# A change to a kernel

A Trainium2 kernel in raw Bass for eight cores. Each change is traced through the code before it is run; then its result is given, and at the end why.

## The inputs

From the reference program:

~~~python
D_MODEL = 1024
BATCH = 1
SEQ = 1024
DEPTH = 1
CHUNK = 64
N_MIXERS = 2
N_FOX = (DEPTH + N_MIXERS - 1) // N_MIXERS
N_S5 = DEPTH // N_MIXERS
FOX_HEADS = 16
FOX_HEAD_DIM = 64
FOX_WIDTH = FOX_HEADS * FOX_HEAD_DIM
Q_BLOCK = 128
FORGET_BIAS_INIT = 2.0
S5_WIDTH = D_MODEL
S5_GROUP = 16
S5_GROUPS = S5_WIDTH // S5_GROUP
S5_STATE = 64
DT_MIN = 1e-3
DT_MAX = 1e-1
PLE_DIM = 256
RMS_EPS = 1e-6
NEG_INF = -1e30
kernel_name = "fox_s5_interleaved_sandwich_ple"
~~~

The reference program's inputs, by name, type and shape, before any split over the cores:

~~~text
x: float32 [1, 1024, 1024]
p: float32 [1, 1, 1024, 256]
ln_pre: float32 [1, 1024]
ln_post: float32 [1, 1024]
fox_w_in: float32 [1, 1024, 4112]
fox_b_f: float32 [1, 16]
fox_w_out: float32 [1, 1024, 1024]
s5_w_in: float32 [0, 1024, 2048]
s5_lambda_re: float32 [0, 64, 64]
s5_lambda_im: float32 [0, 64, 64]
s5_log_dt: float32 [0, 64]
s5_b_re: float32 [0, 64, 64, 16]
s5_b_im: float32 [0, 64, 64, 16]
s5_c_re: float32 [0, 64, 16, 64]
s5_c_im: float32 [0, 64, 16, 64]
s5_d: float32 [0, 1024]
s5_w_glu: float32 [0, 1024, 1024]
s5_b_glu: float32 [0, 1024]
s5_w_out: float32 [0, 1024, 1024]
ple_w_proj: float32 [1, 256, 1024]
ple_w_gate: float32 [1, 1024, 1024]
ple_b_gate: float32 [1, 1024]
~~~

## The kernel

This version passes the check below. Parts that the changes do not touch are left out, as marked.

~~~python
from contextlib import ExitStack
import numpy as np
import concourse.bass as bass
from concourse import mybir
from concourse.alu_op_type import AluOpType as ALU
F32 = mybir.dt.float32
F32R = mybir.dt.float32r
ACT = mybir.ActivationFunctionType
CORES = 8
P = 128
D = 1024
T = 1024
KT = D // P
TT = T // P
HEADS = 16
HD = 64
PAIRS = HEADS // 2
OWN = P // CORES
PLE = 256
PK = PLE // P
EPS = 1e-6
NEG = -1e30
BIG = 3e38
HALF = 512
SCALE = HD ** -0.5
MMS = 3
S_HALF = (0, 0, 1)
M_HALF = (0, 1, 0)
CHUNK_HEADS = (5, 5, 6)
HEAD_AT = (0, 5, 10)
CHUNKS = len(CHUNK_HEADS)
CHUNK_W = [n * HD + (HEADS if c == 0 else 0) for c, n in enumerate(CHUNK_HEADS)]
FIRST_COLS, LATER_COLS = slice(0, CHUNK_W[0]), slice(CHUNK_W[0], 2 * CHUNK_W[0])
FIRST_PARTS = (slice(0, 2 * P), slice(2 * P, 4 * P), slice(4 * P, T))
WARM_UP = (13, 5)
FIRST_AT = tuple(part.start // P for part in FIRST_PARTS)
STAGES = 4
BLOCK = 32
ROW_AT = 2 * (TT + 1)
KK = KT // 2
EARLY_END = 2 * KK - 1
UNITS = ([("V", c, i) for c in range(CHUNKS) for i in range(KK)]
         + [(kind, h, i) for kind, h in (("Q", 0), ("Q", 1), ("Z", 0)) for i in range(KK)]
         + [("K", 0, 0)] + [("Z", 1, i) for i in range(KK)]
         + [("K", 1, 0), ("K", 2, 0), ("E", 1, 0), ("K", 3, 0), ("Y", 0, 0), ("K", 4, 0), ("Y", 0, 1), ("K", 5, 0),
            ("K", 6, 0), ("Y", 0, 2), ("K", 7, 0), ("Y", 1, 0), ("Y", 1, 1), ("Y", 1, 2), ("Y", 0, 3), ("Y", 1, 3), ("E", 0, 0)]
         + [("G", h, i) for h in range(2) for i in range(KK)])
UNIT = {u: n for n, u in enumerate(UNITS)}
FIRST_K = UNIT["K", 1, 0]
def unit_width(u):
    kind, c, _ = UNITS[u]
    return 2 * CHUNK_W[c] if kind == "V" else D
FIRST_Q = UNIT["Q", 0, 0]
SPLIT_AT = (["A", "B", "kt1", "pt", "vs"] * len(UNITS))[:FIRST_K]
SPLIT_AT += ["A", "B", "xqt", "A", "w01", "B", "vc0", "A", "B", "vc1", "A", "vc2", "B", "kt0", "A", "x0", "er"]
SPLIT_AT += [f"x{n}" for n in range(1, KT)] + ["w01"]
RAW_AT = [u % 3 if u < FIRST_Q else (0, 1, 2, "lp", "cb")[(u - FIRST_Q) % 5] if u < FIRST_K else 2 if u == FIRST_K
          else "in " + SPLIT_AT[u] for u in range(len(UNITS))]
def prior(places, u):
    before = [w for w in range(u) if places[w] == places[u]]
    return before[-1] if before else None
LO_DVE = [(kind == "V" and n < 2) or (u < FIRST_K and kind in "QZK" and u % 3 != 0)
          or (kind, n, i) in (("E", 0, 0), ("G", 1, 2), ("G", 1, 3)) for u, (kind, n, i) in enumerate(UNITS)]
def valid(kt):
    return P - OWN * kt
TURN_BANK = ((0, 1, 5), (2, 3, 4, 6, 7))
TURN_W = sum(valid(k) for k in TURN_BANK[0])
TURN_AT = {k: (b, sum(valid(j) for j in ks[:i])) for b, ks in enumerate(TURN_BANK) for i, k in enumerate(ks)}
SB, A_BANK, B_BANK = 0, 7, 3
TB = [4] * (HEADS - 1) + [2]
OB = [6] * (HEADS - 1) + [0]
OT = 6
Q_BANK, Z_BANK = (2, 4), (5, 6)
Y_BANK, E_BANK, G_BANK, X1_BANK = (7, 1), (2, 3), (0, 4, 7), (5, 6, 1, 5)
FINISH = (slice(0, HALF), slice(HALF, HALF + HALF // 2), slice(HALF + HALF // 2, D))
QUARTERS = 4
FILL = ([("K", p, h, k) for p in range(PAIRS) for h in range(2) for k in range(KT)]
        + [("Y", 0, h, k) for h in range(2) for k in range(KT - 2)])
LEAD = 4
def order():
    out, at = [], 0
    def fill(n):
        nonlocal at
        for f in FILL[at:at + n]:
            out.append(("fill", *f))
            if f[0] == "K" and f[3] == KT - 1:
                out.append(("k_drain", f[1], f[2]))
        at += n
    def split(*units):
        out.extend(("split", UNIT[u]) for u in units)
    def load(*units):
        out.extend(("load", UNIT[u]) for u in units)
    split(*(("Q", 1, i) for i in range(KK)))
# ... lines 94 to 99 left out
    fill(KT)
    split(("K", 1, 0))
    fill(KT)
    out += [("group", "Z", 1, k) for k in range(KT)] + [("z_gate", 1)]
    out += [("v_split", 0)]
    fill(LEAD)
    early = ([("E", 1, 0)], [("Y", 0, 0)], [("Y", 0, 1)], [], [("Y", 0, 2)], [],
             [("Y", 1, 0), ("Y", 1, 1), ("Y", 1, 2)])
    for pr in range(PAIRS - 1):
        h0, h1 = 2 * pr, 2 * pr + 1
        units = ([("K", pr + 2, 0)] if pr + 2 < PAIRS else []) + early[pr]
        load(*units)
        out += [("logits", pr), ("v_split", h1), ("reduce", pr, 0), ("exp", pr, 0)]
        if pr:
            out += [("o_sum", h0 - 1), ("gate", h0 - 1)]
        out += [("reduce", pr, 1), ("exp", pr, 1), ("bias", pr + 1)]
        fill(4)
        if pr:
            out += [("gate_turn", pr - 1), ("gate_split", pr - 1)]
        fill(1)
        out += [("turn", h0), ("turn_split", h0)]
        split(*units[:2])
        fill(3)
        out += [("weigh", h0), ("fold", h0), ("turn", h1), ("turn_split", h1)]
        out += [("v_split", h1 + 1), ("mask", pr + 1, 0), ("mask", pr + 1, 1)]
        fill(3)
        out += [("o_sum", h0), ("gate", h0)]
        fill(3)
        out += [("weigh", h1), ("fold", h1)]
        fill(2)
        split(*units[2:])
    pr, h0, h1 = PAIRS - 1, HEADS - 2, HEADS - 1
    load(("Y", 0, 3), ("Y", 1, 3), ("E", 0, 0))
    out += [("late_load", 0)]
    load(*(("G", 0, i) for i in range(KK - 1)))
    out += [("late_load", 1)]
    load(("G", 0, KK - 1))
    out += [("late_load", 2)]
    load(*(("G", 1, i) for i in range(KK)))
    out += [("logits", pr), ("v_split", h1)]
    split(("Y", 0, 3), ("Y", 1, 3))
    out += [("reduce", pr, 0), ("exp", pr, 0), ("o_sum", h0 - 1), ("gate", h0 - 1), ("reduce", pr, 1), ("exp", pr, 1)]
    fill(4)
    out += [("gate_turn", pr - 1), ("gate_split", pr - 1)]
    out += [("turn", h0), ("turn_split", h0), ("turn", h1), ("turn_split", h1)]
    fill(1)
    out += [("weigh", h0), ("fold", h0), ("weigh", h1), ("fold", h1)]
    out += [("hi", UNIT["E", 0, 0]), ("p_hi",)]
    split(("G", 0, 0), ("G", 0, 1))
    fill(1)
    out += [("o_sum", h0), ("gate", h0), ("o_sum", h1), ("gate", h1)]
    out += [("p_lo",), ("lo", UNIT["E", 0, 0]), ("root_table",)]
    fill(2)
    out += [("gate_turn", pr), ("gate_split", pr)]
    split(("G", 0, 2))
    out += [("bias_split",)]
    out += [("fill", "Y", 0, n, KT - 2) for n in range(2)] + [("fill", "Y", 0, n, KT - 1) for n in range(2)]
    out += [("post_norm",), ("hi", UNIT["G", 0, 3])] + [("fill", "E", 0, n, k) for k in range(PK) for n in range(2)]
    out += [("x1_sum", 0), ("x1_turn", 0), ("x1_sum", 1), ("x1_turn", 1), ("lo", UNIT["G", 0, 3])]
    out += [("gate_bias", n) for n in range(len(FINISH))]
    for q in range(QUARTERS):
        out += [("x1_split", q)]
        if q + 2 < QUARTERS:
            out += [("x1_sum", q + 2)]
        out += [("group", "G", 0, 2 * q + k) for k in range(2)]
        if q + 2 < QUARTERS:
            out += [("x1_turn", q + 2)]
        if q:
            split(("G", 1, q - 1))
    split(("G", 1, KK - 1))
    out += [("sigmoid_table",), ("finish", 0)]
    for part in (1, 2):
        out += [("group", "G", part, k) for k in range(KT)] + [("finish", part)]
    return out
ORDER = order()
def build(nc, x_t, x_n, xq, xq_t, p_t, mask, w_units, f_bias, g_pre, g_post, b_gate, scratch, rstd_row, out):
    with ExitStack() as ctx:
        def sb(name, shape, dt):
            return ctx.enter_context(nc.sbuf_tensor(name, shape, dt))
        def sem(name):
            return ctx.enter_context(nc.semaphore(name))
        vs = sb("vs", [P, 2, TT, 2, HD], F32R)
        qt = sb("qt", [P, 2, PAIRS, P], F32R)
        cb = sb("cb", [P, 2, T], F32)
        mask_sb = sb("mask_sb", [P, T], F32)
        pt = sb("pt", [P, 2, 2, 2 * TURN_W], F32R)
        sz = sb("sz", [P, D], F32)
        kw = sb("kw", [P, HALF], F32)
        ident = sb("ident", [P, P], F32)
        fold_ident = sb("fold_ident", [P, HD], F32)
        ones = sb("ones", [P, P], F32)
        ones_r = sb("ones_r", [1, P], F32R)
        fl = sb("fl", [P, TT, HEADS], F32)
        oz = sb("oz", [P, P], F32)
# ... lines 194 to 202 left out
        def shared(name, shape):
            with nc.sbuf_tensor(name, shape, F32) as first:
                pass
            return first, sb(name + "_split", shape, F32R)
        xh_raw, xh = shared("xh", [P, KT, T])
        xl_raw, xl = shared("xl", [P, KT, T])
        kt_raw, kt_ = shared("kt_", [P, 2, 2, T])
        xqt_raw, xqt = shared("xqt", [P, 2, KT, P])
        wsp_raw, wsp = shared("wsp", [P, 2, 2, D])
        v, v_w = shared("v", [P, TT, D])
        wraw, wraw_w = shared("wraw", [P, 3, D])
        lp, lp_w = shared("lp", [P, 2, T])
        rstd_b, rstd_w = shared("rstd_b", [P, T])
        ps = ctx.enter_context(nc.psum_tensor("ps", [P, 8, HALF], F32))
        def f32(ap):
            return ap.bitcast(F32)
        def half(n):
            return slice(n * HALF, (n + 1) * HALF)
        def halves(ap):
            return ap[:, 0], ap[:, 1]
        def v_cols(pr):
            return v_w[:, :, pr * P:(pr + 1) * P]
        split_place = {f"x{k}": halves((xh, xl)[k // 4][:, k % 4 * 2:k % 4 * 2 + 2]) for k in range(KT)}
        split_place |= {"xqt": halves(xqt[:].rearrange("p s k q -> p s (k q)")), "A": halves(wsp[:, 0]), "B": halves(wsp[:, 1]),
                        "kt0": halves(kt_[:, 0]), "kt1": halves(kt_[:, 1]),
                        "vs": halves(vs[:].rearrange("p a t h d -> p (a t h d)").rearrange("p (h n) -> p h n", h=2)),
                        "pt": halves(pt[:].rearrange("p a b n -> p (a b n)")[:, 0:2 * D].rearrange("p (h n) -> p h n", h=2))}
        split_place |= {f"vc{n}": (v_cols(2 * n), v_cols(2 * n + 1)) for n in range(3)}
        split_place |= {"w01": (wraw_w[:, 0], wraw_w[:, 1]), "er": (wraw_w[:, 2], rstd_w[:])}
        place_raw = {f"x{k}": (xh_raw, xl_raw)[k // 4][:, k % 4 * 2 + 1] for k in range(KT)}
        place_raw |= {"xqt": xqt_raw[:, 1].rearrange("p k q -> p (k q)"), "A": wsp_raw[:, 0, 1], "B": wsp_raw[:, 1, 1],
                      "kt0": kt_raw[:, 0, 1], "w01": wraw[:, 1], "er": rstd_b[:]}
        place_raw |= {f"vc{n}": v[:, :, (2 * n + 1) * P:(2 * n + 2) * P] for n in range(3)}
        raw_place = {0: wraw[:, 0], 1: wraw[:, 1], 2: wraw[:, 2], "lp": lp[:, 1], "cb": cb[:, 1]}
        def w_split(u, h):
            ap = split_place[SPLIT_AT[u]][h]
            return ap if len(ap.shape) == 3 else ap[:, 0:unit_width(u)]
        def w_cols(u, h, at, n):
            ap = split_place[SPLIT_AT[u]][h]
            return ap[:, at // P:(at + n) // P] if len(ap.shape) == 3 else ap[:, at:at + n]
        def w_raw(u):
            return raw_place[RAW_AT[u]][:, 0:unit_width(u)] if RAW_AT[u] in raw_place else place_raw[SPLIT_AT[u]]
        x_rows = (lp[:, 0], lp[:, 1], cb[:, 0], cb[:, 1])
        gate_work = (lp[0:HEADS, 0], lp[0:HEADS, 1], cb[0:HEADS, 0], cb[0:HEADS, 1])
        xq_raw, xq_first, q_nat = sz, rstd_b, lp[:, 0]
        p_raw, p_sp = kw[:, 0:PLE], kt_[:, 1, :, 0:PLE].rearrange("p s (k n) -> p s k n", k=PK)
        x1, yg, work = v[:, 2], v[:, 3], v[:, 4]
        xq_last, g_post_b, b_row = mask_sb, cb[:, 1], cb[0:1, 0]
        b_sp = (lp_w[0:1, 0], lp_w[0:1, 1])
        x_in = [sem(f"x_in{k}") for k in range(KT)]
        w_in = {r: sem(f"w_in_{r}".replace(" ", "_")) for r in dict.fromkeys(RAW_AT)}
        cb_in = [sem(f"cb_in{r}") for r in range(2)]
        (g_pre_in, bf_in, xq_in, xq_t_in, p_in, mask_in, gates_out, xq_last_in, g_post_in, b_in, out_done) = map(sem, (
            "g_pre_in", "bf_in", "xq_in", "xq_t_in", "p_in", "mask_in", "gates_out", "xq_last_in", "g_post_in", "b_in",
            "out_done"))
# ... lines 258 to 267 left out
        (q_ready, q_copied, q_turned, qt_hi, qt_lo, z_ready, z_sig, z_gated, p_hi, p_lo) = map(
            sem, ("q_ready", "q_copied", "q_turned", "qt_hi", "qt_lo", "z_ready",
                  "z_sig", "z_gated", "p_hi", "p_lo"))
        (k_ready, k_whole, k_hi, k_lo, cb_masked, logits_ready, logits_set, probs_set, turned, pt_hi, pt_lo) = map(sem, (
            "k_ready", "k_whole", "k_hi", "k_lo", "cb_masked", "logits_ready", "logits_set", "probs_set", "turned",
            "pt_hi", "pt_lo"))
        (vs_hi, vs_lo, pv_done, folded, rinv_set, o_summed, oz_set, oz_turned, oz_hi, oz_lo) = map(sem, (
            "vs_hi", "vs_lo", "pv_done", "folded", "rinv_set", "o_summed", "oz_set", "oz_turned", "oz_hi", "oz_lo"))
# ... lines 276 to 281 left out
        def lo_done(u):
            return (w_lo_dve if LO_DVE[u] else w_lo_pool), sum(LO_DVE[w] == LO_DVE[u] for w in range(u + 1))
        def loaded(u):
            return w_in[RAW_AT[u]], 16 * sum(RAW_AT[w] == RAW_AT[u] for w in range(u + 1))
        def used(u):
            kind, n, i = UNITS[u]
            if kind == "K":
                return k_ready, 2 * n + 2
            if kind == "E" and n == PK - 1:
                return ple_ready, 2
            if kind != "E" and i == KK - 1:
                return (v_ready, (n + 1) * TT) if kind == "V" else ({"Q": q_ready, "Z": z_ready, "Y": y_ready, "G": g_ready}[kind], n + 1)
            inner = [w for w in range(u + 1) if UNITS[w][0] == "E" and UNITS[w][1] < PK - 1
                     or UNITS[w][0] not in "KE" and UNITS[w][2] < KK - 1]
            return w_used, len(inner)
        @block.sync
        def _(sp):
            def place_free(u):
                kind, n, i = UNITS[u]
                if kind == "K":
                    sp.wait_ge(*used(prior(SPLIT_AT, u)))
                elif SPLIT_AT[u] == "xqt":
                    sp.wait_ge(z_ready, 2)
# ... lines 305 to 307 left out
                elif SPLIT_AT[u] == "w01":
                    sp.wait_ge(*used(UNIT["Y", 0, 0]))
                elif SPLIT_AT[u][:2] == "vc":
                    sp.wait_ge(vs_lo, 4 * int(SPLIT_AT[u][2]) + 4)
                elif SPLIT_AT[u] == "B":
                    sp.wait_ge(k_ready, 2 * PAIRS - 2)
                elif SPLIT_AT[u] == "kt0":
                    sp.wait_ge(logits_ready, HEADS - 2)
                elif SPLIT_AT[u] == "er":
                    sp.wait_ge(*lo_done(FIRST_K))
                    sp.wait_ge(k_whole, 2 * PAIRS)
                else:
                    sp.wait_ge(k_ready, 2 * PAIRS)
            def load_unit(u):
                before = prior(RAW_AT, u)
                if RAW_AT[u] not in raw_place:
                    place_free(u)
                elif before is not None:
                    sp.wait_ge(*lo_done(before))
                elif RAW_AT[u] in ("lp", "cb"):
                    sp.wait_ge(gate_dve, 6)
                raw, unit = w_raw(u), w_units[u, :, 0:unit_width(u)]
                if len(raw.shape) == 3:
                    unit = unit.rearrange("p (t n) -> p t n", t=TT)
                sp.dma_start(raw, unit).then_inc(w_in[RAW_AT[u]], 16)
            def load_bias(pr):
                for r in range(2):
                    if pr:
                        sp.wait_ge(logits_set, 2 * pr - 1 + r)
                    elif r == 1:
                        sp.wait_ge(*lo_done(max(u for u in range(FIRST_K) if RAW_AT[u] == "cb")))
                    sp.dma_start(cb[:, r], scratch[2 * pr + r:2 * pr + r + 1, :].to_broadcast([P, T])).then_inc(cb_in[r], 16)
            def load_rows(t):
                if t >= STAGES:
                    sp.wait_ge(squares, t - STAGES + 1)
                sp.dma_start(x_rows[t % STAGES], x_n[t]).then_inc(row_in[t % STAGES], 16)
# ... lines 344 to 380 left out
            for what, *a in ORDER:
# ... lines 382 to 385 left out
                if what == "late_load" and a[0] == 0:
                    sp.wait_ge(k_lo, 2 * PAIRS)
                    sp.dma_start(p_raw.rearrange("p (k n) -> p k n", k=PK), p_t).then_inc(p_in, 16)
                if what == "late_load" and a[0] == 1:
                    sp.wait_ge(cb_masked, HEADS)
                    sp.dma_start(xq_last[:], xq).then_inc(xq_last_in, 16)
                if what == "late_load" and a[0] == 2:
                    sp.wait_ge(logits_set, HEADS - 1)
                    sp.dma_start(b_row, b_gate).then_inc(b_in, 16)
                    sp.wait_ge(logits_set, HEADS)
                    sp.dma_start(g_post_b, g_post.to_broadcast([P, D])).then_inc(g_post_in, 16)
            for n, part in enumerate(FINISH):
                sp.wait_ge(g_add, n + 1)
                sp.dma_start(out[:, part], yg[:, part]).then_inc(out_done, 16)
            sp.wait_ge(out_done, 16 * len(FINISH))
        @block.gpsimd
        def _(pool):
            tt = nc.gpsimd.tensor_tensor
            def split_lo(u):
                if not LO_DVE[u]:
                    pool.wait_ge(w_hi, u + 1)
                    tt(w_split(u, 1), w_raw(u), f32(w_split(u, 0)), ALU.subtract).then_inc(w_lo_pool, 1)
            nc.gpsimd.memset(ident[:], 0.0).then_inc(zeros_set, 1)
            nc.gpsimd.memset(fold_ident[:], 0.0).then_inc(zeros_set, 1)
            nc.gpsimd.memset(ones[:], 1.0).then_inc(const_set, 1)
            pool.wait_ge(zeros_set, 2)
            nc.gpsimd.affine_select(out=ident[:], in_=ident[:], compare_op=ALU.not_equal, fill=1.0, base=0,
                                    pattern=[[-1, P]], channel_multiplier=1).then_inc(const_set, 1)
            for r in range(2):
                pool.wait_ge(const_set, r + 2)
                nc.gpsimd.affine_select(out=fold_ident[:], in_=fold_ident[:], compare_op=ALU.not_equal, fill=1.0,
                                        base=-HD * r, pattern=[[-1, HD]], channel_multiplier=1).then_inc(const_set, 1)
            for u in range(FIRST_Q + KK):
                split_lo(u)
            for what, *a in ORDER:
                if what in ("split", "lo"):
                    if a[0] == UNIT["G", 0, KK - 1]:
                        pool.wait_ge(x1_set, 2)
                    split_lo(a[0])
                elif what == "mask":
                    pr, r = a
                    if pr == 0 and r == 0:
                        pool.wait_ge(mask_in, 16)
                    pool.wait_ge(cb_in[r], 16 * (pr + 1))
                    tt(cb[:, r], cb[:, r], mask_sb[:], ALU.add).then_inc(cb_masked, 1)
                elif what == "v_split":
                    h = a[0]
                    pool.wait_ge(vs_hi, h + 1)
                    tt(vs[:, h % 2, :, 1, :], v[:, :, h * HD:(h + 1) * HD], f32(vs[:, h % 2, :, 0, :]),
                       ALU.subtract).then_inc(vs_lo, 1)
        @block.tensor
        def _(pe):
            mm = nc.tensor.matmul
            turn = nc.tensor.transpose
            def v_chunk(c, tiles):
                w = CHUNK_W[c]
                for k in range(KT):
# ... lines 443 to 445 left out
                    if c == 0 and k < 2:
                        pe.wait_ge(*(lo_done(0) if k else (w0_lo, 1)))
                    elif k % 2 == 0:
                        pe.wait_ge(*lo_done(u))
# ... lines 450 to 478 left out
            def group(kind, n, h, k):
# ... lines 480 to 492 left out
                if kind == "K" and first and h == 0 and n:
                    pe.wait_ge(k_whole, 2 * n - 1)
                if kind == "K" and first and h == 1 and n:
                    pe.wait_ge(logits_set, 2 * n)
                if kind == "Y" and first:
                    if h == 0:
                        pe.wait_ge(k_whole, 2 * PAIRS - 1)
                    else:
                        pe.wait_ge(logits_set, HEADS - 1)
                if kind == "Y":
                    pe.wait_ge(oz_lo, k + 1)
                if kind == "E" and first:
                    pe.wait_ge(p_lo, 1)
                    pe.wait_ge(pt_lo, HEADS)
                if kind == "G":
                    pe.wait_ge(x1_lo, k // 2 + 1)
                for e in range(MMS):
                    s, m = S_HALF[e], M_HALF[e]
                    if kind == "K":
                        lhs, rhs = w_split(u, s)[:, k * P:(k + 1) * P], (xh, xl)[m][:, k, half(h)]
                    elif kind == "E":
                        lhs, rhs = p_sp[:, s, k], w_split(u, m)[:, half(h)]
                    else:
                        part = FINISH[h] if kind == "G" else slice(0, HALF)
                        n_cols = part.stop - part.start
                        lhs, rhs = (qt if kind == "Y" else xqt)[:, s, k], w_cols(u, m, k % 2 * HALF + part.start % HALF, n_cols)
                    to = ps[:, bank, 0:n_cols if kind in "QZYG" else HALF]
                    if len(rhs.shape) == 3:
# ... lines 521 to 527 left out
            for what, *a in ORDER:
# ... lines 529 to 567 left out
                elif what == "weigh":
                    h = a[0]
                    pe.wait_ge(pt_lo, h + 1)
                    pe.wait_ge(vs_lo, h + 1)
                    if h == HEADS - 1:
                        pe.wait_ge(logits_set, HEADS)
# ... lines 574 to 591 left out
                    pe.wait_ge(oz_set, 2 * pr + 2)
                    turn(ps[:, OT, 3 * P:4 * P], oz[:], ident[:]).then_inc(oz_turned, 1)
                elif what == "gate_bias":
                    n = a[0]
                    pe.wait_ge(b_lo, 1)
                    pe.wait_ge(*((oz_set, HEADS), (pt_lo, HEADS - 1), (y_scaled, 1))[n])
                    part = FINISH[n]
                    for h in range(2):
                        mm(ps[:, G_BANK[n], 0:part.stop - part.start], ones_r[:], b_sp[h][:, part], start=(h == 0), stop=False)
                elif what == "x1_turn":
                    n = a[0]
                    pe.wait_ge(x1_set, n + 1)
                    pe.wait_ge(*((oz_lo, PAIRS), (oz_lo, PAIRS), (y_scaled, 2), (x1_lo, 1))[n])
                    for i in range(2):
                        m = turn(ps[:, X1_BANK[n], i * P:(i + 1) * P], x1[:, (2 * n + i) * P:(2 * n + i + 1) * P], ident[:])
                    m.then_inc(x1_turned, 1)
        @block.scalar
        def _(act):
            A = nc.scalar.activation
            def split_hi(u):
                act.wait_ge(*loaded(u))
                if u <= FIRST_K and prior(SPLIT_AT, u) is not None:
                    act.wait_ge(*used(prior(SPLIT_AT, u)))
                A(w_split(u, 0), w_raw(u), ACT.Copy).then_inc(w_hi, 1)
            def load_table(func):
                A(idle[:], ones[:, 0:1], func)
# ... lines 618 to 626 left out
            act.wait_ge(*loaded(0))
            A(w_split(0, 0)[:, LATER_COLS], w_raw(0)[:, LATER_COLS], ACT.Copy).then_inc(w_hi, 1)
            for k in range(1, KT):
                act.wait_ge(x_in[k], 16)
# ... lines 631 to 633 left out
            def square_rows(t):
                act.wait_ge(row_in[t % STAGES], 16 * (t // STAGES + 1))
                A(x_rows[t % STAGES], x_rows[t % STAGES], ACT.Square, accum_out=col[:, 0, t:t + 1]).then_inc(squares, 1)
# ... lines 637 to 640 left out
            for c in range(CHUNKS):
# ... lines 642 to 653 left out
                if c == 0:
# ... lines 655 to 660 left out
                    act.wait_ge(xq_scaled, 1)
                    A(xqt[:, 0].rearrange("p k n -> p (k n)"), xq_raw[:], ACT.Copy).then_inc(xqt_hi, 1)
                    act.wait_ge(col_dve, 1)
                    A(col[:, 3], col[:, 1], ACT.Sqrt).then_inc(col_act, 1)
# ... lines 665 to 671 left out
            for what, *a in ORDER:
                if what in ("split", "hi"):
                    split_hi(a[0])
                elif what == "q_drain":
# ... lines 676 to 678 left out
                    act.wait_ge(q_ready, n + 1)
                    A(q_nat[:, half(n)], ps[:, Q_BANK[n]], ACT.Copy, scale=col[:, 2, TT:TT + 1]).then_inc(q_copied, 1)
                elif what == "q_split":
                    for n in range(2):
                        act.wait_ge(q_turned, n + 1)
                        A(qt[:, 0, 4 * n:4 * n + 4].rearrange("p i q -> p (i q)"), ps[:, n], ACT.Copy).then_inc(qt_hi, 1)
                elif what == "z_gate":
                    n = a[0]
                    act.wait_ge(z_ready, n + 1)
                    A(sz[:, half(n)], ps[:, Z_BANK[n]], ACT.Sigmoid, scale=col[:, 2, TT:TT + 1]).then_inc(z_sig, 1)
                elif what == "p_hi":
                    act.wait_ge(p_in, 16)
                    act.wait_ge(logits_ready, HEADS)
                    A(p_sp[:, 0].rearrange("p k n -> p (k n)"), p_raw, ACT.Copy).then_inc(p_hi, 1)
                elif what == "bias_split":
                    act.wait_ge(b_in, 16)
                    act.wait_ge(turned, HEADS)
                    A(ones_r[:], ones[0:1], ACT.Copy).then_inc(b_hi, 1)
                    A(b_sp[0], b_row, ACT.Copy).then_inc(b_hi, 1)
                elif what == "k_drain":
                    pr, n = a
                    act.wait_ge(k_whole, 2 * pr + n + 1)
                    A(kt_[:, pr % 2, 0, half(n)], kw[:], ACT.Copy).then_inc(k_hi, 1)
                elif what == "v_split":
                    h = a[0]
# ... lines 704 to 710 left out
                elif what == "exp":
                    pr, r = a
                    h = 2 * pr + r
                    act.wait_ge(logits_set, h + 1)
                    A(lp[:, r], lp[:, r], ACT.Exp, scale=-1.0, bias=nmax[:, h:h + 1], accum_out=rsum[:, h:h + 1]).then_inc(probs_set, 1)
                elif what in ("root_table", "sigmoid_table"):
                    load_table(ACT.Sqrt if what == "root_table" else ACT.Sigmoid)
# ... lines 718 to 727 left out
                elif what == "post_norm":
                    for n in range(2):
                        act.wait_ge(y_ready, n + 1)
                        A(work[:, half(n)], ps[:, Y_BANK[n]], ACT.Square, scale=D ** -0.5, accum_out=ycol[:, n:n + 1]).then_inc(y_squared, 1)
                    act.wait_ge(ycol_dve, 1)
                    A(ycol[:, 3:4], ycol[:, 2:3], ACT.Sqrt).then_inc(ycol_act, 1)
                elif what == "x1_split":
                    n = a[0]
                    act.wait_ge(x1_turned, n + 1)
                    A(xqt[:, 0, 2 * n:2 * n + 2].rearrange("p k q -> p (k q)"), ps[:, X1_BANK[n], 0:2 * P], ACT.Copy).then_inc(x1_hi, 1)
                elif what == "finish":
                    n = a[0]
# ... lines 740 to 743 left out
        def _(dve):
            tt, ts, stt = nc.vector.tensor_tensor, nc.vector.tensor_scalar, nc.vector.scalar_tensor_tensor
            def split_lo(u):
                if LO_DVE[u]:
                    dve.wait_ge(w_hi, u + 1)
                    tt(w_split(u, 1), w_raw(u), f32(w_split(u, 0)), ALU.subtract).then_inc(w_lo_dve, 1)
            def refine(mean, work_, factor, result, done, count, act_done):
                dve.wait_ge(act_done, 1)
                nc.vector.reciprocal(factor, work_).then_inc(done, 1)
                dve.wait_ge(done, count + 1)
                tt(work_, factor, factor, ALU.mult).then_inc(done, 1)
                dve.wait_ge(done, count + 2)
                tt(work_, work_, mean, ALU.mult).then_inc(done, 1)
                dve.wait_ge(done, count + 3)
                ts(work_, work_, -0.5, 1.5, ALU.mult, ALU.add).then_inc(done, 1)
                dve.wait_ge(done, count + 4)
                tt(result, factor, work_, ALU.mult).then_inc(done, 1)
                dve.wait_ge(done, count + 5)
            def x_rest(k, tokens, done):
                stt(out=xl[:, k, tokens], in0=v[:, k, tokens], scalar=g_pre_sb[:, k:k + 1], in1=f32(xh[:, k, tokens]),
                    op0=ALU.mult, op1=ALU.subtract).then_inc(done, 1)
            def first_lo(cols, hi, lo):
                dve.wait_ge(hi, 1)
                tt(w_split(0, 1)[:, cols], w_raw(0)[:, cols], f32(w_split(0, 0)[:, cols]), ALU.subtract).then_inc(lo, 1)
            dve.wait_ge(w0_in, 16)
            nc.vector.tensor_copy(w_split(0, 0)[:, FIRST_COLS], w_raw(0)[:, FIRST_COLS]).then_inc(w0_hi, 1)
            first_lo(FIRST_COLS, w0_hi, w0_lo)
            dve.wait_ge(g_pre_in, 16)
# ... lines 772 to 782 left out
            for c in range(CHUNKS):
# ... lines 784 to 786 left out
                if c == 1:
# ... lines 788 to 790 left out
                    v0 = v[:, :, 0:CHUNK_HEADS[0] * HD]
                    tt(fl[:], fl[:], rstd[:, :, None].to_broadcast([P, TT, HEADS]), ALU.mult).then_inc(v_scaled, 1)
                    tt(v0, v0, rstd[:, :, None].to_broadcast([P, TT, CHUNK_HEADS[0] * HD]), ALU.mult).then_inc(v_scaled, 1)
                for t in range(1, TT, 2):
                    dve.wait_ge(v_ready, c * TT + t + 1)
                    scale = col[:, 2, t:t + 1] if c else 1.0
                    if c == 0:
                        ts(fl[:, t, :], ps[:, t, w:w + HEADS], 1.0, None, ALU.mult)
                    ts(v[:, t, at:at + w], ps[:, t, 0:w], scale, None, ALU.mult).then_inc(v_used_dve, 1)
                if c == 0:
                    for u in range(EARLY_END, 2 * KK):
                        split_lo(u)
                    dve.wait_ge(xq_t_in, 16)
                    xq3 = xq_raw[:].rearrange("p (k n) -> p k n", k=KT)
                    tt(xq3, xq3, g_pre_sb[:, :, None].to_broadcast([P, KT, P]), ALU.mult).then_inc(xq_scaled, 1)
                    dve.wait_ge(xqt_hi, 1)
                    tt(xqt[:, 1].rearrange("p k n -> p (k n)"), xq_raw[:], f32(xqt[:, 0].rearrange("p k n -> p (k n)")),
                       ALU.subtract).then_inc(xqt_lo, 1)
                    dve.wait_ge(squares, TT)
                    dve.wait_ge(xq_squared, 1)
                    ts(col[:, 1], col[:, 0], 1.0 / D, EPS, ALU.mult, ALU.add).then_inc(col_dve, 1)
                    refine(col[:, 1], col[:, 3], col[:, 2], col[:, 2], col_dve, 1, col_act)
                    nc.vector.transpose(kw[:, 0:BLOCK], col[:].rearrange("p a b -> p (a b)")[:, 0:BLOCK]).then_inc(row_turned, 1)
                if c == 1:
# ... lines 815 to 818 left out
                    dve.wait_ge(gate_dve, 1)
                    stt(out=w2, in0=w1, scalar=-1.0, in1=w1, op0=ALU.mult, op1=ALU.min).then_inc(gate_dve, 1)
                    dve.wait_ge(gate_act, 2)
                    stt(out=w2, in0=w1, scalar=0.0, in1=w3, op0=ALU.min, op1=ALU.subtract).then_inc(gate_dve, 1)
                    nc.vector.memset(w0, 1.0).then_inc(gate_dve, 1)
                    dve.wait_ge(gate_dve, 4)
                    nc.vector.tensor_tensor_scan(w1, w0, w2, 0.0, ALU.mult, ALU.add).then_inc(gate_dve, 1)
                    dve.wait_ge(gate_dve, 5)
                    ts(w0, w1, -1.0 / SCALE, None, ALU.mult).then_inc(gate_dve, 1)
            for what, *a in ORDER:
                if what in ("split", "lo"):
# ... lines 830 to 836 left out
                elif what == "z_gate":
                    n = a[0]
                    dve.wait_ge(z_sig, n + 1)
                    stt(out=sz[:, half(n)], in0=ps[:, Z_BANK[n]], scalar=col[:, 2, TT:TT + 1], in1=sz[:, half(n)],
                        op0=ALU.mult, op1=ALU.mult).then_inc(z_gated, 1)
                elif what == "bias_split":
                    dve.wait_ge(b_hi, 2)
                    tt(b_sp[1], b_row, f32(b_sp[0]), ALU.subtract).then_inc(b_lo, 1)
                elif what == "p_lo":
                    dve.wait_ge(p_hi, 1)
                    tt(p_sp[:, 1].rearrange("p k n -> p (k n)"), p_raw,
                       f32(p_sp[:, 0].rearrange("p k n -> p (k n)")), ALU.subtract).then_inc(p_lo, 1)
                elif what == "k_drain":
                    pr, n = a
# ... lines 851 to 854 left out
                    else:
                        dve.wait_ge(k_lo, i)
                    tt(kw[:], ps[:, (A_BANK, B_BANK)[n]], rstd_b[:, half(n)], ALU.mult).then_inc(k_whole, 1)
                    dve.wait_ge(k_hi, i + 1)
                    tt(kt_[:, pr % 2, 1, half(n)], kw[:], f32(kt_[:, pr % 2, 0, half(n)]), ALU.subtract).then_inc(k_lo, 1)
                elif what == "reduce":
                    pr, r = a
# ... lines 862 to 884 left out
                elif what == "gate":
# ... lines 886 to 892 left out
                    stt(out=oz[:, h % 2 * HD:(h % 2 + 1) * HD], in0=ps[:, OB[h], at:at + HD], scalar=rinv[:, h:h + 1],
                        in1=sz[:, h * HD:(h + 1) * HD], op0=ALU.mult, op1=ALU.mult).then_inc(oz_set, 1)
                elif what == "gate_split":
                    pr = a[0]
                    dve.wait_ge(oz_hi, pr + 1)
                    tt(qt[:, 1, pr], ps[:, OT, 3 * P:4 * P], f32(qt[:, 0, pr]), ALU.subtract).then_inc(oz_lo, 1)
                elif what == "post_norm":
                    dve.wait_ge(g_post_in, 16)
                    dve.wait_ge(y_squared, 1)
                    stt(out=yg[:, half(0)], in0=ps[:, Y_BANK[0]], scalar=-0.5, in1=g_post_b[:, half(0)],
                        op0=ALU.mult, op1=ALU.mult).then_inc(y_scaled, 1)
                    mean, root, inv, work_, factor = (ycol[:, i:i + 1] for i in range(2, 7))
                    dve.wait_ge(y_squared, 2)
                    ts(mean, ycol[:, 0:1], ycol[:, 1:2], EPS, ALU.add, ALU.add).then_inc(ycol_dve, 1)
                    stt(out=yg[:, half(1)], in0=ps[:, Y_BANK[1]], scalar=-0.5, in1=g_post_b[:, half(1)],
                        op0=ALU.mult, op1=ALU.mult).then_inc(y_scaled, 1)
                    dve.wait_ge(ycol_act, 1)
                    nc.vector.reciprocal(inv, root).then_inc(ycol_dve, 1)
                    dve.wait_ge(ycol_dve, 2)
                    stt(out=work_, in0=inv, scalar=mean, in1=inv, op0=ALU.mult, op1=ALU.mult).then_inc(ycol_dve, 1)
                    dve.wait_ge(ycol_dve, 3)
                    stt(out=factor, in0=work_, scalar=-3.0, in1=inv, op0=ALU.add, op1=ALU.mult).then_inc(ycol_dve, 1)
                    dve.wait_ge(ycol_dve, 4)
                elif what == "x1_sum":
                    n = a[0]
                    if n == 0:
                        dve.wait_ge(xq_last_in, 16)
                    dve.wait_ge(y_scaled, n // 2 + 1)
                    part = slice(n * 2 * P, (n + 1) * 2 * P)
                    stt(out=x1[:, part], in0=yg[:, part], scalar=ycol[:, 6:7], in1=xq_last[:, part],
                        op0=ALU.mult, op1=ALU.add).then_inc(x1_set, 1)
                elif what == "x1_split":
                    n = a[0]
                    dve.wait_ge(x1_hi, n + 1)
                    rows = slice(2 * n, 2 * n + 2)
                    tt(xqt[:, 1, rows].rearrange("p k q -> p (k q)"), ps[:, X1_BANK[n], 0:2 * P],
                       f32(xqt[:, 0, rows].rearrange("p k q -> p (k q)")), ALU.subtract).then_inc(x1_lo, 1)
                elif what == "finish":
                    n = a[0]
# ... lines 932 to 934 left out
                    dve.wait_ge(g_sig, n + 1)
                    tt(yg[:, part], ps[:, E_BANK[min(n, 1)], cols], work[:, part], ALU.mult).then_inc(g_mul, 1)
                    dve.wait_ge(g_mul, n + 1)
                    tt(yg[:, part], yg[:, part], x1[:, part], ALU.add).then_inc(g_add, 1)
def own_tokens(core):
    p = np.arange(P)
    return (TT - 1 - p // OWN) * P + OWN * core + p % OWN
def lay_out_units(w_in, w_out, w_gate, w_ple):
    wq, wk, wv, wz, wf = np.split(w_in, [D, 2 * D, 3 * D, 4 * D], axis=1)
    units = np.zeros((len(UNITS), P, D), np.float32)
    halves = {"Q": wq, "Z": wz, "Y": w_out, "G": w_gate}
    for u, (kind, n, i) in enumerate(UNITS):
# ... lines 947 to 961 left out
def kernel(**inputs):
# ... lines 963 to 966 left out
    shared = {
        "x_t": np.ascontiguousarray(x.T).reshape(KT, P, T),
        "x_n": np.ascontiguousarray(x).reshape(TT, P, D),
        "w_units": lay_out_units(a["fox_w_in"][0], a["fox_w_out"][0], a["ple_w_gate"][0], a["ple_w_proj"][0]),
        "f_bias": np.ascontiguousarray(a["fox_b_f"][0].reshape(HEADS, 1)),
        "g_pre": np.ascontiguousarray(a["ln_pre"][0].reshape(KT, P).T),
# ... lines 973 to 976 left out
    for core in range(CORES):
# ... lines 978 to 986 left out
    aps = {n: nc.dram_tensor(n, v.shape, F32, kind="ExternalInput").ap() for n, v in cores[0].items()}
    scratch = nc.dram_tensor("scratch", (HEADS, T), F32, kind="Internal").ap()
    rstd_row = nc.dram_tensor("rstd_row", (TT, P), F32, kind="Internal").ap()
    out = nc.dram_tensor("out", (P, D), F32, kind="ExternalOutput").ap()
# ... lines 991 to 993 left out
    for core in range(CORES):
# ... lines 995 to 997 left out
~~~

## The check

Each version is built for the chip and then run in the instruction-level simulator with its race detector on. The run must end, and the outputs must be finite and agree with the reference within bounds. A version can fail by a data race, a semaphore race, a deadlock, NaN or inf, wrong values, a read of memory that it has not written, or a refusal by the build. The simulator fills memory that was never written with NaN and refuses most reads of bytes that still belong to an earlier tile.

## Change 1, to the kernel above

~~~diff
--- before.py
+++ after.py
@@ -43,7 +43,7 @@
          + [(kind, h, i) for kind, h in (("Q", 0), ("Q", 1), ("Z", 0)) for i in range(KK)]
          + [("K", 0, 0)] + [("Z", 1, i) for i in range(KK)]
          + [("K", 1, 0), ("K", 2, 0), ("E", 1, 0), ("K", 3, 0), ("Y", 0, 0), ("K", 4, 0), ("Y", 0, 1), ("K", 5, 0),
-            ("K", 6, 0), ("Y", 0, 2), ("K", 7, 0), ("Y", 1, 0), ("Y", 1, 1), ("Y", 1, 2), ("Y", 0, 3), ("Y", 1, 3), ("E", 0, 0)]
+            ("K", 6, 0), ("Y", 0, 2), ("K", 7, 0), ("Y", 1, 0), ("Y", 1, 1), ("Y", 1, 2), ("E", 0, 0), ("Y", 0, 3), ("Y", 1, 3)]
          + [("G", h, i) for h in range(2) for i in range(KK)])
 UNIT = {u: n for n, u in enumerate(UNITS)}
 FIRST_K = UNIT["K", 1, 0]
@@ -52,7 +52,7 @@
     return 2 * CHUNK_W[c] if kind == "V" else D
 FIRST_Q = UNIT["Q", 0, 0]
 SPLIT_AT = (["A", "B", "kt1", "pt", "vs"] * len(UNITS))[:FIRST_K]
-SPLIT_AT += ["A", "B", "xqt", "A", "w01", "B", "vc0", "A", "B", "vc1", "A", "vc2", "B", "kt0", "A", "x0", "er"]
+SPLIT_AT += ["A", "B", "xqt", "A", "w01", "B", "vc0", "A", "B", "vc1", "A", "vc2", "B", "kt0", "wv", "A", "x0"]
 SPLIT_AT += [f"x{n}" for n in range(1, KT)] + ["w01"]
 RAW_AT = [u % 3 if u < FIRST_Q else (0, 1, 2, "lp", "cb")[(u - FIRST_Q) % 5] if u < FIRST_K else 2 if u == FIRST_K
           else "in " + SPLIT_AT[u] for u in range(len(UNITS))]
@@ -60,7 +60,7 @@
     before = [w for w in range(u) if places[w] == places[u]]
     return before[-1] if before else None
 LO_DVE = [(kind == "V" and n < 2) or (u < FIRST_K and kind in "QZK" and u % 3 != 0)
-          or (kind, n, i) in (("E", 0, 0), ("G", 1, 2), ("G", 1, 3)) for u, (kind, n, i) in enumerate(UNITS)]
+          or (kind, n, i) in (("G", 0, 3), ("G", 1, 2), ("G", 1, 3)) for u, (kind, n, i) in enumerate(UNITS)]
 def valid(kt):
     return P - OWN * kt
 TURN_BANK = ((0, 1, 5), (2, 3, 4, 6, 7))
@@ -103,22 +103,26 @@
     out += [("group", "Z", 1, k) for k in range(KT)] + [("z_gate", 1)]
     out += [("v_split", 0)]
     fill(LEAD)
-    early = ([("E", 1, 0)], [("Y", 0, 0)], [("Y", 0, 1)], [], [("Y", 0, 2)], [],
-             [("Y", 1, 0), ("Y", 1, 1), ("Y", 1, 2)])
+    early = ([("E", 1, 0)], [("Y", 0, 0)], [("Y", 0, 1)], [], [("Y", 0, 2)], [("Y", 1, 0)],
+             [("Y", 1, 1), ("Y", 1, 2), ("E", 0, 0)])
     for pr in range(PAIRS - 1):
         h0, h1 = 2 * pr, 2 * pr + 1
-        units = ([("K", pr + 2, 0)] if pr + 2 < PAIRS else []) + early[pr]
-        load(*units)
+        last = pr == PAIRS - 2
+        keys = [] if last else [("K", pr + 2, 0)]
+        load(*keys, *(early[pr] if last else []))
         out += [("logits", pr), ("v_split", h1), ("reduce", pr, 0), ("exp", pr, 0)]
         if pr:
             out += [("o_sum", h0 - 1), ("gate", h0 - 1)]
         out += [("reduce", pr, 1), ("exp", pr, 1), ("bias", pr + 1)]
+        load(*([] if last else early[pr]))
         fill(4)
         if pr:
             out += [("gate_turn", pr - 1), ("gate_split", pr - 1)]
         fill(1)
+        if last:
+            split(early[pr][0])
         out += [("turn", h0), ("turn_split", h0)]
-        split(*units[:2])
+        split(*keys, *(early[pr][1:] if last else early[pr]))
         fill(3)
         out += [("weigh", h0), ("fold", h0), ("turn", h1), ("turn_split", h1)]
         out += [("v_split", h1 + 1), ("mask", pr + 1, 0), ("mask", pr + 1, 1)]
@@ -127,9 +131,8 @@
         fill(3)
         out += [("weigh", h1), ("fold", h1)]
         fill(2)
-        split(*units[2:])
     pr, h0, h1 = PAIRS - 1, HEADS - 2, HEADS - 1
-    load(("Y", 0, 3), ("Y", 1, 3), ("E", 0, 0))
+    load(("Y", 0, 3), ("Y", 1, 3))
     out += [("late_load", 0)]
     load(*(("G", 0, i) for i in range(KK - 1)))
     out += [("late_load", 1)]
@@ -144,29 +147,21 @@
     out += [("turn", h0), ("turn_split", h0), ("turn", h1), ("turn_split", h1)]
     fill(1)
     out += [("weigh", h0), ("fold", h0), ("weigh", h1), ("fold", h1)]
-    out += [("hi", UNIT["E", 0, 0]), ("p_hi",)]
+    out += [("p_hi",)]
     split(("G", 0, 0), ("G", 0, 1))
     fill(1)
     out += [("o_sum", h0), ("gate", h0), ("o_sum", h1), ("gate", h1)]
-    out += [("p_lo",), ("lo", UNIT["E", 0, 0]), ("root_table",)]
     fill(2)
-    out += [("gate_turn", pr), ("gate_split", pr)]
-    split(("G", 0, 2))
-    out += [("bias_split",)]
+    out += [("gate_turn", pr), ("gate_split", pr), ("root_table",), ("p_lo",), ("bias_split",)]
     out += [("fill", "Y", 0, n, KT - 2) for n in range(2)] + [("fill", "Y", 0, n, KT - 1) for n in range(2)]
-    out += [("post_norm",), ("hi", UNIT["G", 0, 3])] + [("fill", "E", 0, n, k) for k in range(PK) for n in range(2)]
-    out += [("x1_sum", 0), ("x1_turn", 0), ("x1_sum", 1), ("x1_turn", 1), ("lo", UNIT["G", 0, 3])]
-    out += [("gate_bias", n) for n in range(len(FINISH))]
-    for q in range(QUARTERS):
-        out += [("x1_split", q)]
-        if q + 2 < QUARTERS:
-            out += [("x1_sum", q + 2)]
-        out += [("group", "G", 0, 2 * q + k) for k in range(2)]
-        if q + 2 < QUARTERS:
-            out += [("x1_turn", q + 2)]
-        if q:
-            split(("G", 1, q - 1))
-    split(("G", 1, KK - 1))
+    out += [("gate_bias", 0), ("gate_bias", 1), ("post_norm",), ("hi", UNIT["G", 0, 2])]
+    out += [("fill", "E", 0, n, k) for k in range(PK) for n in range(2)] + [("gate_bias", 2)]
+    out += [("x1_sum", 0), ("x1_turn", 0), ("x1_sum", 1), ("x1_turn", 1)]
+    out += [("x1_split", 0), ("x1_sum", 2), ("group", "G", 0, 0), ("x1_turn", 2), ("x1_split", 1), ("x1_sum", 3), ("group", "G", 0, 1)]
+    out += [("lo", UNIT["G", 0, 2]), ("hi", UNIT["G", 0, 3]), ("x1_split", 2), ("x1_turn", 3), ("group", "G", 0, 2), ("group", "G", 0, 3)]
+    out += [("lo", UNIT["G", 0, 3]), ("x1_split", 3)]
+    out += [("group", "G", 0, k) for k in range(4, KT)]
+    split(*(("G", 1, i) for i in range(KK)))
     out += [("sigmoid_table",), ("finish", 0)]
     for part in (1, 2):
         out += [("group", "G", part, k) for k in range(KT)] + [("finish", part)]
@@ -180,10 +175,10 @@
             return ctx.enter_context(nc.semaphore(name))
         vs = sb("vs", [P, 2, TT, 2, HD], F32R)
         qt = sb("qt", [P, 2, PAIRS, P], F32R)
-        cb = sb("cb", [P, 2, T], F32)
         mask_sb = sb("mask_sb", [P, T], F32)
         pt = sb("pt", [P, 2, 2, 2 * TURN_W], F32R)
         sz = sb("sz", [P, D], F32)
+        rstd_b = sb("rstd_b", [P, T], F32)
         kw = sb("kw", [P, HALF], F32)
         ident = sb("ident", [P, P], F32)
         fold_ident = sb("fold_ident", [P, HD], F32)
@@ -212,7 +207,7 @@
         v, v_w = shared("v", [P, TT, D])
         wraw, wraw_w = shared("wraw", [P, 3, D])
         lp, lp_w = shared("lp", [P, 2, T])
-        rstd_b, rstd_w = shared("rstd_b", [P, T])
+        cb, cb_w = shared("cb", [P, 2, T])
         ps = ctx.enter_context(nc.psum_tensor("ps", [P, 8, HALF], F32))
         def f32(ap):
             return ap.bitcast(F32)
@@ -228,10 +223,10 @@
                         "vs": halves(vs[:].rearrange("p a t h d -> p (a t h d)").rearrange("p (h n) -> p h n", h=2)),
                         "pt": halves(pt[:].rearrange("p a b n -> p (a b n)")[:, 0:2 * D].rearrange("p (h n) -> p h n", h=2))}
         split_place |= {f"vc{n}": (v_cols(2 * n), v_cols(2 * n + 1)) for n in range(3)}
-        split_place |= {"w01": (wraw_w[:, 0], wraw_w[:, 1]), "er": (wraw_w[:, 2], rstd_w[:])}
+        split_place |= {"w01": (wraw_w[:, 0], wraw_w[:, 1]), "wv": (wraw_w[:, 2].rearrange("p (t n) -> p t n", t=TT), v_cols(6))}
         place_raw = {f"x{k}": (xh_raw, xl_raw)[k // 4][:, k % 4 * 2 + 1] for k in range(KT)}
         place_raw |= {"xqt": xqt_raw[:, 1].rearrange("p k q -> p (k q)"), "A": wsp_raw[:, 0, 1], "B": wsp_raw[:, 1, 1],
-                      "kt0": kt_raw[:, 0, 1], "w01": wraw[:, 1], "er": rstd_b[:]}
+                      "kt0": kt_raw[:, 0, 1], "w01": wraw[:, 1], "wv": v[:, :, 6 * P:7 * P]}
         place_raw |= {f"vc{n}": v[:, :, (2 * n + 1) * P:(2 * n + 2) * P] for n in range(3)}
         raw_place = {0: wraw[:, 0], 1: wraw[:, 1], 2: wraw[:, 2], "lp": lp[:, 1], "cb": cb[:, 1]}
         def w_split(u, h):
@@ -246,9 +241,9 @@
         gate_work = (lp[0:HEADS, 0], lp[0:HEADS, 1], cb[0:HEADS, 0], cb[0:HEADS, 1])
         xq_raw, xq_first, q_nat = sz, rstd_b, lp[:, 0]
         p_raw, p_sp = kw[:, 0:PLE], kt_[:, 1, :, 0:PLE].rearrange("p s (k n) -> p s k n", k=PK)
-        x1, yg, work = v[:, 2], v[:, 3], v[:, 4]
+        x1, yg, work = rstd_b, sz, lp[:, 1]
         xq_last, g_post_b, b_row = mask_sb, cb[:, 1], cb[0:1, 0]
-        b_sp = (lp_w[0:1, 0], lp_w[0:1, 1])
+        b_sp = (lp_w[0:1, 0], cb_w[0:1, 0])
         x_in = [sem(f"x_in{k}") for k in range(KT)]
         w_in = {r: sem(f"w_in_{r}".replace(" ", "_")) for r in dict.fromkeys(RAW_AT)}
         cb_in = [sem(f"cb_in{r}") for r in range(2)]
@@ -313,9 +308,9 @@
                     sp.wait_ge(k_ready, 2 * PAIRS - 2)
                 elif SPLIT_AT[u] == "kt0":
                     sp.wait_ge(logits_ready, HEADS - 2)
-                elif SPLIT_AT[u] == "er":
+                elif SPLIT_AT[u] == "wv":
                     sp.wait_ge(*lo_done(FIRST_K))
-                    sp.wait_ge(k_whole, 2 * PAIRS)
+                    sp.wait_ge(vs_lo, HEADS - 2)
                 else:
                     sp.wait_ge(k_ready, 2 * PAIRS)
             def load_unit(u):
@@ -419,8 +414,8 @@
                 split_lo(u)
             for what, *a in ORDER:
                 if what in ("split", "lo"):
-                    if a[0] == UNIT["G", 0, KK - 1]:
-                        pool.wait_ge(x1_set, 2)
+                    if a[0] == UNIT["G", 0, 2]:
+                        pool.wait_ge(x1_set, QUARTERS)
                     split_lo(a[0])
                 elif what == "mask":
                     pr, r = a
@@ -511,7 +506,7 @@
                     if kind == "K":
                         lhs, rhs = w_split(u, s)[:, k * P:(k + 1) * P], (xh, xl)[m][:, k, half(h)]
                     elif kind == "E":
-                        lhs, rhs = p_sp[:, s, k], w_split(u, m)[:, half(h)]
+                        lhs, rhs = p_sp[:, s, k], w_cols(u, m, h * HALF, HALF)
                     else:
                         part = FINISH[h] if kind == "G" else slice(0, HALF)
                         n_cols = part.stop - part.start
@@ -595,6 +590,8 @@
                     n = a[0]
                     pe.wait_ge(b_lo, 1)
                     pe.wait_ge(*((oz_set, HEADS), (pt_lo, HEADS - 1), (y_scaled, 1))[n])
+                    if n == 2:
+                        pe.wait_ge(y_squared, 1)
                     part = FINISH[n]
                     for h in range(2):
                         mm(ps[:, G_BANK[n], 0:part.stop - part.start], ones_r[:], b_sp[h][:, part], start=(h == 0), stop=False)
@@ -602,6 +599,8 @@
                     n = a[0]
                     pe.wait_ge(x1_set, n + 1)
                     pe.wait_ge(*((oz_lo, PAIRS), (oz_lo, PAIRS), (y_scaled, 2), (x1_lo, 1))[n])
+                    if n == 2:
+                        pe.wait_ge(y_squared, 2)
                     for i in range(2):
                         m = turn(ps[:, X1_BANK[n], i * P:(i + 1) * P], x1[:, (2 * n + i) * P:(2 * n + i + 1) * P], ident[:])
                     m.then_inc(x1_turned, 1)
@@ -904,8 +903,6 @@
                     mean, root, inv, work_, factor = (ycol[:, i:i + 1] for i in range(2, 7))
                     dve.wait_ge(y_squared, 2)
                     ts(mean, ycol[:, 0:1], ycol[:, 1:2], EPS, ALU.add, ALU.add).then_inc(ycol_dve, 1)
-                    stt(out=yg[:, half(1)], in0=ps[:, Y_BANK[1]], scalar=-0.5, in1=g_post_b[:, half(1)],
-                        op0=ALU.mult, op1=ALU.mult).then_inc(y_scaled, 1)
                     dve.wait_ge(ycol_act, 1)
                     nc.vector.reciprocal(inv, root).then_inc(ycol_dve, 1)
                     dve.wait_ge(ycol_dve, 2)
@@ -917,6 +914,9 @@
                     n = a[0]
                     if n == 0:
                         dve.wait_ge(xq_last_in, 16)
+                    if n == 2:
+                        stt(out=yg[:, half(1)], in0=ps[:, Y_BANK[1]], scalar=-0.5, in1=g_post_b[:, half(1)],
+                            op0=ALU.mult, op1=ALU.mult).then_inc(y_scaled, 1)
                     dve.wait_ge(y_scaled, n // 2 + 1)
                     part = slice(n * 2 * P, (n + 1) * 2 * P)
                     stt(out=x1[:, part], in0=yg[:, part], scalar=ycol[:, 6:7], in1=xq_last[:, part],
~~~

### Trace

1. Hunks in order.
 - UNITS: `("E", 0, 0)` moves before `("Y", 0, 3)`.
 - SPLIT_AT: place `er` goes, `wv` comes.
 - LO_DVE: E00 goes to Pool, G03 to DVE.
 - `order()`: early loads, splits, biases, p_lo, root table and the G phase are regrouped.
 - Buffers: `rstd_b` becomes plain, `cb` becomes shared. `x1`, `yg`, `work` become `rstd_b`, `sz`, `lp[:, 1]`. `b_sp[1]` becomes `cb_w[0:1, 0]`.
 - SP: `wv` waits `vs_lo` 14. Pool: G02 waits `x1_set` 4.
 - PE: E uses `w_cols`; `gate_bias` 2 and `x1_turn` 2 gain `y_squared` waits.
 - DVE: the `yg` half 1 product moves into `x1_sum` 2.

2. Unit to place. From FIRST_K: K1 A, K2 B, E1 xqt, K3 A, Y00 w01, K4 B, Y01 vc0, K5 A, K6 B, Y02 vc1, K7 A, Y10 vc2, Y11 B, Y12 kt0, E00 wv, Y03 A, Y13 x0, G00..G12 x1..x7, G13 w01. Seventeen list entries, seven x, one w01: 25 units, 25 places.

3. `w_hi` is compared with `u + 1`, so is the hi order the UNITS order? K1; K2,E1; K3,Y00; K4,Y01; K5; K6,Y02; K7,Y10; Y11,Y12,E00; Y03,Y13; G00,G01; hi G02; hi G03; G10..G13. It is identical. Pool lows run ..Y12, E00, Y03, Y13, G00, G01, G02, G10, G11. DVE lows run G03, G12, G13. Both ascend, so the `lo_done` counts hold, and each unit gets one hi and one lo.

4. `used()` counts. E00 is inner for `w_used`, while Y03 and Y13 (i = 3) are not, so the move changes no count. G13's wait on `used(UNIT["Y", 0, 0])` is the same number.

5. Can SP block for ever in the loop? At pr = 5 it loads K7 (`k_ready` 12), does bias(6) (`logits_set` 11, 12), then Y10 (`vs_lo` 12). v_split 11 stands at the start of pr 5, before Pool reaches the Y10 split. At pr = 6, Y11 needs `k_ready` 14 (K6 fills ended in pr 5), Y12 needs `logits_ready` 14 (the logits of pair 6), and E00 needs `vs_lo` 14. v_split 13 comes right after logits 6 on both Act and Pool. Ahead of it on Pool stand mask(6), fed by bias(6), and the K7 and Y10 splits, already loaded. None needs SP's pr 6 work, and bias(7) follows. No cycle. At pr 1, Y00's place wait lies in left-out lines 305-307; the diff does not alter it, and only the load's position moves later.

6. Fill use. Sixteen fills per pair, four ahead: pr 6 runs K7 fills 4..15 and Y half 0, k 0..3 (Y00, Y01). The last pair runs k 4,5 (Y02), then half 1 k 0,1 (Y10), k 2,3 (Y11), k 4,5 (Y12). Each was split earlier in every queue.

7. Place `wv`. Low and raw are v columns 768..895, heads 12 and 13; `vs_lo` 14 means heads 0..13 have both halves made, since Pool waits `vs_hi` h+1 first. Could a reader remain? weigh reads `vs`, not `v`. Hi is `wraw` slot 2, whose last raw is K1; `lo_done(FIRST_K)` (Pool, since K1 is not LO_DVE) is waited for before the DMA, and Act writes hi only after the DMA. w01 covers slots 0 and 1 only. Raw and low coincide element by element, as in vc. Shapes are [P, 8, 128] for both halves and the raw.

8. E matmul. `w_cols(u, m, h * HALF, HALF)` gives blocks 0:4 or 4:8 for `wv` and columns 0:512 or 512:1024 for E1 in xqt. The 3-D output handling (lines 521-527) is left out, so whether it names `n_cols`, unbound for E, cannot be seen.

9. `x1 = rstd_b`. The last printed reader is k_drain on DVE. DVE then waits `k_hi`, and later waits chained through Act and PE, before `x1_sum` 0. The removed `er` place leaves no unit load in these bytes. Old `rstd_w` has no other printed use.

10. `yg = sz`. The last reader is gate 15 on DVE. gate_split(7) waits `oz_hi` 8, which follows PE's `oz_set` 16, so the write in post_norm is ordered behind it. `x1` and `yg` are tensor handles where there were APs; every printed use slices them.

11. `work = lp[:, 1]`. Act's Square follows bias_split, which waits `turned` 16, so head 15's probabilities are read. `b_sp[1]` no longer lies there. It now overlays `b_row`: Act copies `b_row` to `lp` slot 0 first (`b_hi` 2), then DVE subtracts in place, same partition and columns. `b_row` itself waits `logits_set` 15, the last head of cb slot 0. `cb_w` comes from `shared`, with the same dtype pair as `lp_w`. The moved `rstd_b` and `cb` keep the byte total.

12. PSUM. The Trainium skill (PSUM page) makes any two engines in one bank and quadrant a collision, reads included.
 - gate_bias 0: bank 0 after `oz_set` 16.
 - gate_bias 1: bank 4 after `pt_lo` 15, head 15 turning in bank 2.
 - gate_bias 2: bank 7, read by Act Square and by DVE; both `y_squared` 1 and `y_scaled` 1 are waited for.
 - x1_turn 2: bank 1, same two readers, waits `y_squared` 2 and `y_scaled` 2.
 - x1_turn 3: bank 5 again, after `x1_lo` 1.
 The moved DVE read of bank 1 comes after DVE's own wait on `y_squared` 2. No other start hits banks 0 or 4 between bias and G groups.

13. Tail order. DVE: p_lo, bias_split, post_norm, x1_sum 0,1, x1_split 0, x1_sum 2 (`y_scaled` 2 just made), x1_split 1, x1_sum 3, x1_split 2, lo G03, x1_split 3. PE: Y, bias 0 and 1 (`b_lo` ready), E, bias 2, turns 0 and 1, G k0, turn 2, G k1, turn 3, G k2,3, G k4.... Act: x1_split 0, 1, hi G03, x1_split 2, 3. Does Pool's `x1_set` 4 before lo G02 close a loop? x1_sum 3 needs `x1_hi` 2 and nothing of G02, first used at G k4. No loop. `ycol_dve` still counts 1..4.

14. xqt reuse. E1's weights sit in xqt until the E matmuls; x1_split writes follow `x1_turned`, issued by PE after E. The skill (TensorE page) says matmuls complete in program order, so the weights are read first.

15. Root table. Exp is finished and Sqrt comes in post_norm; the load lies between. E waits `p_lo` 1, now after gate_split, still before E in DVE's order.

16. Weighing. No fault was found. The riskiest new access is the DMA of E00 into v columns 768..895, closed by `sp.wait_ge(vs_lo, HEADS - 2)` with `lo_done(FIRST_K)` for `wraw` slot 2. What remains is the unseen 3-D handling for E and the unseen body of DVE's split branch. The forecast is a pass.

Verdict before the run: it passes the check (chance of passing: 86 in 100).

### Result

The version passed the check.

## Why change 1 passed

A near version failed with a data race:

~~~text
PsumBankConflict: PSUM bank conflict (core 0): DVE READ(ps) and the earlier Activation READ(ps) both use PSUM bank 7, partitions 0-31, and nothing orders them: the earlier instruction is Activation instruction #175 and engine DVE is only synchronized with Activation instructions through #174.
Prior Instruction I-2837 : ACT Activation wait:S[y_ready]>=1 out=[dt.float32@lp_set+1024:[[2048, 128], [1, 512]], dt.float32@ycol_set:[[7, 128], [1, 1]]] in=[dt.float32@ps_set+3584:[[4096, 128], [1, 512]], 0, 0.03125, 0] func=ActivationFunctionType.Square  update:S[y_squared]++1
[cut]
~~~

From that version to this one:

~~~diff
--- before.py
+++ after.py
@@ -898,11 +898,8 @@
                 elif what == "post_norm":
                     dve.wait_ge(g_post_in, 16)
-                    dve.wait_ge(y_ready, 1)
+                    dve.wait_ge(y_squared, 1)
                     stt(out=yg[:, half(0)], in0=ps[:, Y_BANK[0]], scalar=-0.5, in1=g_post_b[:, half(0)],
                         op0=ALU.mult, op1=ALU.mult).then_inc(y_scaled, 1)
                     mean, root, inv, work_, factor = (ycol[:, i:i + 1] for i in range(2, 7))
-                    dve.wait_ge(y_ready, 2)
-                    stt(out=yg[:, half(1)], in0=ps[:, Y_BANK[1]], scalar=-0.5, in1=g_post_b[:, half(1)],
-                        op0=ALU.mult, op1=ALU.mult).then_inc(y_scaled, 1)
                     dve.wait_ge(y_squared, 2)
                     ts(mean, ycol[:, 0:1], ycol[:, 1:2], EPS, ALU.add, ALU.add).then_inc(ycol_dve, 1)
@@ -918,4 +915,7 @@
                     if n == 0:
                         dve.wait_ge(xq_last_in, 16)
+                    if n == 2:
+                        stt(out=yg[:, half(1)], in0=ps[:, Y_BANK[1]], scalar=-0.5, in1=g_post_b[:, half(1)],
+                            op0=ALU.mult, op1=ALU.mult).then_inc(y_scaled, 1)
                     dve.wait_ge(y_scaled, n // 2 + 1)
                     part = slice(n * 2 * P, (n + 1) * 2 * P)
~~~

The easiest place to break is `post_norm`. Act's `ACT.Square` reads `ps[:, Y_BANK[n]]`, banks 7 and 1, and DVE reads the same banks for `yg`. Two readers in one bank and quadrant must be ordered; the PSUM page of the Trainium skill and the message both give that rule.

For bank 7, `dve.wait_ge(y_squared, 1)` stands before the first product, as it did in the passing kernel. For bank 1, change 1 moves the second product into `x1_sum` with n = 2. In DVE's order that comes after `dve.wait_ge(y_squared, 2)`, which `post_norm` keeps.

The near version waited `y_ready` 1 instead. That proves PE is finished but not Act. Its message names the pair: DVE's read and Act's Square I-2837, which itself waits `y_ready` 1 and increments `y_squared`, both in bank 7. The same version read bank 1 after only `y_ready` 2, likely a second conflict; the message does not name it.

The products before `y_scaled` 1 and 2 now follow the matching squares. PE's added `y_squared` waits before `gate_bias` 2 and `x1_turn` 2 therefore only repeat an order that `y_scaled` already carries. Under `y_ready` alone the one before `gate_bias` 2 would have been needed against Act.

E00's new place is guarded separately by `sp.wait_ge(vs_lo, HEADS - 2)` and `sp.wait_ge(*lo_done(FIRST_K))`.

On a chip. No chip run of this version is shown, and a pass in the simulator leaves that open.

The trace in hindsight. The forecast was right. Step 12 decided it: it put Act's and DVE's reads of banks 7 and 1 side by side and found the moved read behind DVE's own wait for `y_squared` 2. It did not spell out DVE's bank 7 wait, `dve.wait_ge(y_squared, 1)`, the line on which the near version failed.



Step 8 left open the 3-D output handling for E, and step 16 DVE's split branch; both rested on left-out lines. The pass settles that they work in the simulator for this version. Step 5 took Y00's place wait from left-out lines; the run ended, so no deadlock arose there.

To carry over. When a change moves or regroups reads of a PSUM bank that two engines read, check that the second reader waits for the first reader's own completion count, directly or chained through another engine, since the ready count of the matmul that both read orders neither reader against the other.
